# A change to a kernel

A Trainium2 kernel in raw Bass. Each change is traced through the code before it is run; then its result is given, and at the end why.

## The inputs

From the reference program:

~~~python
D_MODEL = 2048
BATCH = 1
SEQ = 512
DEPTH = 1
DEC_BATCH = 8
DEC_SEQ = 4
PAST_LEN = 2048
PAGE_SIZE = 128
HEAD_DIM = 128
MIX_WIDTH = D_MODEL
ATT_WIDTH = MIX_WIDTH // 2
N_ATT_HEADS = ATT_WIDTH // HEAD_DIM
SGU_WIDTH = MIX_WIDTH - ATT_WIDTH
N_SGU_GROUPS = SGU_WIDTH // HEAD_DIM
CHUNK = 128
BRANCHES = ((128, 1), (512, 4), (2048, 16))
ATT_WINDOW = max(w for w, _ in BRANCHES)
BAND = 128
N_KEYS = 128
N_EXPERTS = N_KEYS * N_KEYS
PEER_HEADS = 8
PEER_TOPK = 16
D_QUERY = 256
D_QHALF = D_QUERY // 2
TOK_BLOCK = 128
EPS = 1e-6
IN_SPLITS = (ATT_WIDTH, 2 * ATT_WIDTH, 3 * ATT_WIDTH, 3 * ATT_WIDTH + SGU_WIDTH)
IN_WIDTH = 3 * ATT_WIDTH + 2 * SGU_WIDTH
kernel_name = 'hybrid_dilated_sgu_peer_step'
_drawn_inputs = setup_inputs
def setup_inputs(seed: int = 0) -> dict:
    key = jax.random.key(seed)
    ks = jax.random.split(key, 24)
    f32 = jnp.float32
    def nrm(k, shape, s=1.0):
        return s * jax.random.normal(k, shape, dtype=f32)
    buf = min(ATT_WINDOW, PAST_LEN)
    return {
        'x_prompt': nrm(ks[0], (BATCH, SEQ, D_MODEL)),
        'x_sample': nrm(ks[1], (DEC_BATCH, DEC_SEQ, D_MODEL)),
        'cache_k': nrm(ks[2], (DEPTH, DEC_BATCH, buf, N_ATT_HEADS, HEAD_DIM)),
        'cache_v': nrm(ks[3], (DEPTH, DEC_BATCH, buf, N_ATT_HEADS, HEAD_DIM)),
        'c_prompt': nrm(ks[4], (BATCH, D_MODEL)),
        'c_sample': nrm(ks[5], (DEC_BATCH, D_MODEL)),
        'w_ada': nrm(ks[6], (DEPTH, D_MODEL, 6 * D_MODEL), 0.5 * D_MODEL ** -0.5),
        'b_ada': nrm(ks[7], (DEPTH, 6 * D_MODEL), 0.01),
        'g_norm1': 1.0 + nrm(ks[8], (DEPTH, D_MODEL), 0.02),
        'w_in': nrm(ks[9], (DEPTH, D_MODEL, IN_WIDTH), D_MODEL ** -0.5),
        'ln_v_g': 1.0 + nrm(ks[10], (DEPTH, SGU_WIDTH), 0.02),
        'ln_v_b': nrm(ks[11], (DEPTH, SGU_WIDTH), 0.01),
        'w_spatial': nrm(ks[12], (DEPTH, N_SGU_GROUPS, CHUNK, CHUNK), CHUNK ** -0.5),
        'b_spatial': 1.0 + nrm(ks[13], (DEPTH, N_SGU_GROUPS, CHUNK), 0.02),
        'w_out': nrm(ks[14], (DEPTH, MIX_WIDTH, D_MODEL), MIX_WIDTH ** -0.5),
        'g_norm2': 1.0 + nrm(ks[15], (DEPTH, D_MODEL), 0.02),
        'w_query': nrm(ks[16], (DEPTH, D_MODEL, PEER_HEADS * D_QUERY), D_MODEL ** -0.5),
        'sub_keys': nrm(ks[17], (DEPTH, 2, N_KEYS, D_QHALF), D_QHALF ** -0.5),
        'expert_u': nrm(ks[18], (DEPTH, N_EXPERTS, D_MODEL), D_MODEL ** -0.5),
        'expert_v': nrm(ks[19], (DEPTH, N_EXPERTS, D_MODEL), 0.5),
        'g_final': 1.0 + nrm(ks[20], (D_MODEL,), 0.02),
    }
def setup_inputs(seed=0):
    import zlib
    import numpy as np
    out = dict(_drawn_inputs(seed))
    spreads = {}
    factors = {'b_ada': 3.785,
     'ln_v_g': 2.941,
     'ln_v_b': 5.659,
     'b_spatial': 8.0,
     'g_norm2': 4.566,
     'g_final': 2.86}
    for name, (base, spread) in spreads.items():
        noise = np.random.default_rng([zlib.crc32(name.encode()), seed]).standard_normal(out[name].shape)
        drawn = base * np.exp(spread * noise) if base else spread * noise
        out[name] = jnp.asarray(drawn.astype(out[name].dtype))
    for name, factor in factors.items():
        out[name] = (out[name] * factor).astype(out[name].dtype)
    return out
~~~

## The kernel

This version passes the check below. Parts that the changes do not touch are left out, as marked.

~~~python
import math
from contextlib import ExitStack
import concourse.bass as bass
from concourse import mybir
F32 = mybir.dt.float32
I32 = mybir.dt.int32
U32 = mybir.dt.uint32
ALU = mybir.AluOpType
ACT = mybir.ActivationFunctionType
AX_X = mybir.AxisListType.X
P = 128
D = 2048
KD = D // P
SEQ, NB_P = 512, 4
DECB, DECT = 8, 4
NS = DECB * DECT
NTOK = SEQ + NS
BLOCKS = 5
ROWS = [P] * NB_P + [NS]
H, DH = 8, 128
# ... lines 21 to 27 left out
NKEY = 128
# ... lines 29 to 36 stand in the diff
FAR = 3
NK = CH * P
NKS = NK + NS
GRP = 8
RING = 4
W0 = 0
HT0 = W0 + 2 * KD * NC
MT0 = HT0 + KD * NTOK
Q0 = MT0 + KD * NTOK
# ... lines 46 to 52 stand in the diff
ORDER = (0, NB_P, 1, 2, 3)
# ... lines 54 to 82 left out
def trunk_step(nc, x_prompt, x_sample, cache_k, cache_v, c_prompt, c_sample, w_ada, b_ada, g_norm1, w_in,
# ... lines 84 to 87 left out
    with ctx:
        arena = ctx.enter_context(nc.sbuf_tensor("arena", [P, WORDS], F32))
        ps = ctx.enter_context(nc.psum_tensor("ps", [P, 8, NC], F32))
        mod_dram = nc.dram_tensor("modulation", (1 + DECB, 6 * D), F32, kind="Internal").ap()
        def sem(name):
            return ctx.enter_context(nc.semaphore(name))
        def at(offset, *shape, rows=P):
            n = math.prod(shape)
            v = arena[0:rows, offset:offset + n]
            if len(shape) == 2:
                v = v.rearrange("p (a b) -> p a b", b=shape[1])
            if len(shape) == 3:
                v = v.rearrange("p (a b c) -> p a b c", b=shape[1], c=shape[2])
            return v
        cursor = [C0]
        def const(*shape, rows=P):
            v = at(cursor[0], *shape, rows=rows)
            cursor[0] += math.prod(shape)
            assert cursor[0] <= WORDS
            return v
# ... lines 108 to 115 left out
        v_rows = expert_v.rearrange("l e d -> (l e) d")
# ... lines 117 to 122 stand in the diff
        bias_s = const(NKS)
        bias_new = const(DECB, NS)
# ... lines 125 to 128 left out
        sub_t = const(2, NKEY)
        iota16 = const(TOPK)
        iota_i = const(TOPK).bitcast(I32)
        idx_stage = const(2, GRP).bitcast(I32)
        act_sum = const(2, GRP)
# ... lines 134 to 143 stand in the diff
        x_buf = h_buf = [at(K0 + D * b, D) for b in range(BLOCKS)]
# ... lines 145 to 150 stand in the diff
        wd_in, wd_t = at(Q0 + 4 * AW, G, NS, rows=NS), at(Q0 + 4 * AW + G * NS, G, NS, rows=NS)
        o = HT0
# ... lines 153 to 179 left out
        h2_t = at(MT0, KD, NTOK)
        wq_slot = [at(W0 + KD * NC + s * KD * 256, KD, 256) for s in range(2)]
        o = HT0 + D
        qry_t = [at(o + NTOK * i, NTOK) for i in range(2)]; o += 2 * NTOK
        top_s = at(o, BLOCKS, 2, TOPK); o += BLOCKS * 2 * TOPK
# ... lines 185 to 197 stand in the diff
        gate_all = at(V0 + BLOCKS * SLOTS, BLOCKS, SLOTS)
        sub_in = at(Q0 + 4 * AW + 2 * G * NS, 2, NKEY)
# ... lines 200 to 206 left out
        in_c, in_rows, in_ws, in_wd, in_misc, in_bada = (sem(n) for n in ("in_c", "in_rows", "in_ws", "in_wd", "in_misc", "in_bada"))
        w_loaded = [sem(f"w_loaded{s}") for s in range(2)]
        pool_const = sem("pool_const")
        silu_done = sem("silu_done")
# ... lines 211 to 216 stand in the diff
        tables_done = sem("tables_done")
        norm_ms, norm_rt, norm_h = sem("norm_ms"), sem("norm_rt"), sem("norm_h")
        bank_full, bank_free = sem("bank_full"), sem("bank_free")
# ... lines 220 to 236 left out
        qry_full, qry_free = sem("qry_full"), sem("qry_free")
        sc_full, sc_free = sem("sc_full"), sem("sc_free")
# ... lines 239 to 242 left out
        u_done, v_done = sem("u_done"), sem("v_done")
# ... lines 244 to 250 stand in the diff
        def wait_turn_free(eng, key):
# ... lines 252 to 255 left out
        def turned(ins, key):
            ins.then_inc(turn_full[turn(key)[0] - 5], 1)
# ... lines 258 to 261 left out
        def turn_read(ins, key):
            ins.then_inc(turn_free[turn(key)[0] - 5], 1)
        def wait_turn_read(eng, key):
            bank, n = turn(key)
            eng.wait_ge(turn_free[bank - 5], n + 1)
# ... lines 267 to 274 stand in the diff
        w_query_v = w_query.rearrange("l (k p) n -> p (l k) n", p=P)
        def load_mod(eng, part_of, dst_p, dst_s, s):
            cols = slice(part_of * D, (part_of + 1) * D)
            eng.dma_start(dst_p, mod_dram[0, cols].partition_broadcast(P)).then_inc(s, 16)
            row = mod_dram[1, cols]
            eng.dma_start(dst_s[0:NS, :], bass.AP(row.tensor, row.offset, [[6 * D, DECB], [0, DECT], [1, D]])).then_inc(s, 16)
        block = ctx.enter_context(nc.Block())
        @block.sync
        def _(sp):
            sp.dma_start(c_in[0:1, :], c_prompt).then_inc(in_c, 16)
            sp.dma_start(c_in[1:1 + DECB, :], c_sample).then_inc(in_c, 16)
# ... lines 286 to 305 stand in the diff
                    far = bass.AP(rows.tensor, rows.offset + 512 * c * AW, [[16 * AW, 32], [AW, 4], [1, AW]])
                    sp.dma_start(dst[:, c, :], far).then_inc(s, 16)
                near = rows[PAST - 512:PAST, :].rearrange("(c p) n -> p c n", p=P)
                sp.dma_start(dst[:, FAR:CH, :], near).then_inc(s, 16)
            tile_used(T_OUT - 1)
            def load_keys(b):
                if b >= 2:
                    sp.wait_ge(ss_full, H * (b - 1))
# ... lines 314 to 344 left out
            for q in range(4):
# ... lines 346 to 348 left out
                if q:
                    sp.dma_start(h2[NB_P][r, :], h2[NB_P][0:NS, :]).then_inc(rep_loaded, 16)
        @block.gpsimd
        def _(pool):
            steps = [0]
            def step(ins):
                steps[0] += 1
                ins.then_inc(pool_const, 1)
                pool.wait_ge(pool_const, steps[0])
# ... lines 358 to 366 stand in the diff
            step(nc.gpsimd.iota(tmp_i[1][:, FAR * P:NK].bitcast(I32), pattern=[[-1, 512]], base=512, channel_multiplier=0))
# ... lines 368 to 373 stand in the diff
            v = bias_new.rearrange("p b (k t) -> p b k t", t=DECT)
            step(nc.gpsimd.affine_select(out=v, in_=v, compare_op=ALU.is_equal, fill=NEG, base=0,
                                         pattern=[[1, DECB], [-1, DECB], [0, DECT]], channel_multiplier=0))
            pool.dma_start(ws_in, w_spatial[0].rearrange("g t s -> t g s")).then_inc(in_ws, 16)
            pool.dma_start(ln_g, ln_v_g[0].partition_broadcast(P)).then_inc(in_misc, 16)
            pool.dma_start(ln_b, ln_v_b[0].partition_broadcast(P)).then_inc(in_misc, 16)
# ... lines 380 to 392 left out
            pool.wait_ge(tables_done, 1)
# ... lines 394 to 406 stand in the diff
                    dst = win[b * P:(b + 1) * P, :] if b < NB_P else new
                    pool.dma_start(dst, src[0:ROWS[b], b, :]).then_inc(kv_stored, 16)
            pool.wait_ge(kv_stored, 16 * 2 * BLOCKS)
            pool.wait_ge(ss_full, H * DECB)
            load_mod(pool, 2, gate1_p, gate1_s, gate_loaded)
            pool.wait_ge(os_full, DECB)
            for b in ORDER:
                pool.dma_start(x1[0:ROWS[b], b, :], x_of[b]).then_inc(x1_loaded, 16)
# ... lines 415 to 417 left out
            def gather_groups(src, first, i):
                for par in range(2):
# ... lines 420 to 424 left out
                    for table, slots, loaded, done, ahead in (
                            (u_rows, u_slot, u_loaded, u_done, RING), (v_rows, v_slot, v_loaded, v_done, GRP)):
                        for k in range(GRP):
                            pool.wait_ge(done, n * GRP + k + 1 + ahead - RING)
                            pool.sem_inc(pool_go, 1)
                            nc.gpsimd.indirect_dma_start(
                                out=slots[k % RING], out_offset=None, in_=table,
                                in_offset=bass.IndirectOffsetOnAxis(ap=idx_stage[:, par, k:k + 1], axis=0),
                            ).then_inc(loaded[k % RING], 16)
# ... lines 434 to 439 stand in the diff
            for b in range(1, NB_P):
                with pool.Fori(0, pairs) as i:
# ... lines 442 to 446 left out
        def _(act):
            act.wait_ge(in_c, 32)
            nc.scalar.activation(c_in, c_in, ACT.Silu).then_inc(silu_done, 1)
            def read_turn(key, dst, shape, rows=P):
                bank = wait_turn_full(act, key)
                src = ps[0:rows, bank, 0:math.prod(shape)]
# ... lines 453 to 459 stand in the diff
            read_turn(("wd",), wd_t, (G, NS), rows=NS)
# ... lines 461 to 469 left out
            def read_tile(i, dst, func):
                act.wait_ge(bank_full, i * EV + 1)
                nc.scalar.copy(partial, ps[:, 4, :]).then_inc(bank_free, 1)
                for b in ORDER:
# ... lines 474 to 479 stand in the diff
                act.wait_ge(ln_var, b + 1)
                nc.scalar.activation(stat[0:ROWS[b], 10 + b:11 + b], stat[0:ROWS[b], 10 + b:11 + b], ACT.Sqrt).then_inc(ln_rt, 1)
# ... lines 482 to 496 left out
            for h in range(H):
# ... lines 498 to 503 left out
                for j in range(NB_P):
                    if j == 0 and h:
# ... lines 506 to 511 stand in the diff
            read_turn(("qs",), q_st, (H, NS))
# ... lines 513 to 515 left out
            def turned_keys(b, heads):
                for h in heads:
                    for i in range(2):
                        if i == 0 and b * H + h >= 2:
                            act.wait_ge(ss_full, b * H + h - 1)
# ... lines 521 to 591 left out
            pairs = SLOTS // GRP // 2
# ... lines 593 to 605 left out
        def _(dv):
            chain = [0]
            V = nc.vector
            def link(ins):
                chain[0] += 1
# ... lines 611 to 617 stand in the diff
                for window, dil in WINDOWS[1:]:
# ... lines 619 to 641 left out
            branch_counts(tmp_i[1], dist_s, bias_s, tmp_i[2], tmp_i[3], NKS, P)
# ... lines 643 to 651 stand in the diff
                with dv.Fori(first, end) as i:
                    for s in range(2):
                        dv.wait_ge(ada_full, i * 4 + 2 * s + 1)
                        V.tensor_copy(partial, ps[:, s, :]).then_inc(ada_free, 1)
# ... lines 656 to 662 stand in the diff
                link(V.scalar_tensor_tensor(out=s, in0=mv[:, 0:1], scalar=mv[:, 0:1], in1=mv[:, 1:2], op0=ALU.mult, op1=ALU.add))
                V.tensor_scalar(s, s, EPS, None, ALU.add).then_inc(norm_ms, 1)
                dv.wait_ge(norm_rt, count)
                link(V.reciprocal(s, s))
            for b in range(BLOCKS):
                r = ROWS[b]
                dv.wait_ge(x_loaded[b], 16)
                st = stat[0:r, 16:40]
# ... lines 671 to 682 stand in the diff
                link(V.scalar_tensor_tensor(out=h, in0=x, scalar=stat[0:r, u:u + 1], in1=scale, op0=ALU.mult, op1=ALU.mult))
                V.tensor_tensor(h, h, shift, ALU.add).then_inc(norm_h, 1)
# ... lines 685 to 690 stand in the diff
                g = g_all[0:r, b, :]
                st, mv, sd = stat[0:r, 20:32], stat[0:r, 44:46], stat[0:r, 10 + b:11 + b]
                dv.wait_ge(bank_free, EV + EV + EV_OF[b] + 1)
# ... lines 694 to 696 left out
                V.tensor_scalar(sd, mv[:, 1:2], EPS, None, ALU.add).then_inc(ln_var, 1)
# ... lines 698 to 703 left out
            for b in range(BLOCKS):
                r = ROWS[b]
                bs = bs_p if b < NB_P else bs_s
                for i in range(2):
                    bank = wait_turn_full(dv, ("m", b, i))
                    for g in range(4):
                        cols = slice((4 * i + g) * P, (4 * i + g + 1) * P)
                        ins = V.scalar_tensor_tensor(out=u_all[0:r, b, cols], in0=ps[0:r, bank, g * P:(g + 1) * P],
# ... lines 712 to 827 left out
            wide = [P, BLOCKS, TOPK, TOPK]
            as4 = lambda v: v.rearrange("p b (k a) -> p b k a", a=TOPK)
            for h in range(PH):
                cols = slice(h * TOPK, (h + 1) * TOPK)
                for j in range(2):
                    dv.wait_ge(sc_full, h * 2 + j + 1)
                    top16(lambda b: ps[0:P, 4 + 2 * j, b * NKEY:(b + 1) * NKEY] if b < NB_P else ps[0:NS, 5 + 2 * j, 0:NKEY],
# ... lines 835 to 859 stand in the diff
                s = gate_sum[0:r, 0:n * PH]
                link(V.reduce_sum(s, g, AX_X))
# ... lines 862 to 867 stand in the diff
                    for k in range(GRP):
                        dv.wait_ge(u_loaded[k % RING], (n * 2 + k // RING + 1) * 16)
                        V.tensor_tensor_reduce(out=u_slot[k % RING], in0=u_slot[k % RING], in1=h_rows, scale=1.0, scalar=0.0,
                                               op0=ALU.mult, op1=ALU.add, accum_out=act_sum[:, par, k:k + 1]).then_inc(u_done, 1)
                    dv.wait_ge(gelu_done, n + 1)
                    V.tensor_tensor(coef[:, par, :], act_gelu[:, par, :], gates[:, bass.ds(i * 2 * GRP + par * GRP, GRP)],
                                    ALU.mult).then_inc(coef_done, 1)
            def finish(b):
# ... lines 876 to 881 left out
                link(V.tensor_tensor(acc, acc, gate[0:r, :], ALU.mult))
# ... lines 883 to 889 stand in the diff
                link(V.reciprocal(s, s))
                V.scalar_tensor_tensor(out=x1[0:r, b, :], in0=x1[0:r, b, :], scalar=s, in1=g_fin[0:r, :],
                                       op0=ALU.mult, op1=ALU.mult).then_inc(fin_y, 1)
            pairs = SLOTS // GRP // 2
# ... lines 894 to 907 left out
        def _(pe):
            TT, MM = nc.tensor.transpose, nc.tensor.matmul
# ... lines 910 to 915 stand in the diff
                for src, rows, cols in pieces:
                    ins = TT(ps[0:cols, bank, at_col:at_col + rows], src, ident[0:rows, 0:rows])
                    at_col += rows
                turned(ins, key)
            pe.wait_ge(pool_const, 2)
# ... lines 921 to 927 left out
# ... lines 928 to 972 stand in the diff
                for i in range(2):
                    key = ("m", b, i)
                    bank = wait_turn_free(pe, key)
                    for g in range(4):
                        w = ws_t if b < NB_P else wd_t
                        ins = MM(ps[0:r, bank, g * P:(g + 1) * P], w[0:r, 4 * i + g, 0:r],
                                 g_all[0:r, b, (4 * i + g) * P:(4 * i + g + 1) * P], start=True, stop=True)
                    turned(ins, key)
            for b in range(BLOCKS):
# ... lines 982 to 988 stand in the diff
                turn_many(("q", h), [(q_all[:, b, cols], P, P) for b in range(NB_P)])
# ... lines 990 to 1043 left out
            def batch_values(b):
# ... lines 1045 to 1055 left out
                for g in range(2):
                    for c in range(CH + 1):
                        rows = slice(0, P if c < CH else NS)
                        for j in range(4):
                            cols = slice((4 * g + j) * DH, (4 * g + j + 1) * DH)
                            ins = MM(ps[QUAD * j:QUAD * j + QUAD, 3, g * P:(g + 1) * P], prob_st[rows, c, QUAD * j:QUAD * j + QUAD],
# ... lines 1062 to 1074 left out
                    batch_values(b - 1)
# ... lines 1076 to 1082 stand in the diff
                for g in range(4):
                    turn_many(("h2", b, g), [(h2[b][0:ROWS[b], (4 * g + k) * P:(4 * g + k + 1) * P], ROWS[b], P) for k in range(4)])
            for g in range(4):
# ... lines 1086 to 1115 stand in the diff
                    for k in range(GRP):
                        pe.wait_ge(diag_done, n * GRP + k + 1)
                        pe.wait_ge(v_loaded[k % RING], (n * 2 + k // RING + 1) * 16)
                        for c in range(4):
                            ins = MM(ps[0:rows, bank + c, :], diag[k][:, 0:rows], v_slot[k % RING][:, c * NC:(c + 1) * NC],
                                     start=False, stop=False, skip_group_check=True)
# ... lines 1122 to 1128 stand in the diff
        "ln_v_g", "ln_v_b", "w_spatial", "b_spatial", "w_out", "g_norm2", "w_query", "sub_keys", "expert_u",
# ... lines 1130 to 1147 left out
~~~

## The check

Each version is built for the chip and then run in the instruction-level simulator with its race detector on. The run must end, and the outputs must be finite and agree with the reference within bounds. A version can fail by a data race, a semaphore race, a deadlock, NaN or inf, wrong values, a read of memory that it has not written, or a refusal by the build. The simulator fills memory that was never written with NaN and refuses most reads of bytes that still belong to an earlier tile.

## Change 1, to the kernel above

~~~diff
--- before.py
+++ after.py
@@ -29,8 +29,12 @@
 PH = 8
 TOPK = 16
 SLOTS = PH * TOPK
+HALF = TOPK // 2
+CAND = TOPK + (TOPK - 1) * HALF
 NC = 512
-ADA_T = 6 * D // NC
+FIRST_T = 2 * D // NC
+LATE = (4, 3, 2, 5)
+LATE_T = 4 * D // NC
 IN_T = (3 * AW + 2 * AW) // NC
 OUT_T = D // NC
 CH = 7
@@ -46,7 +50,7 @@
 K0 = Q0 + BLOCKS * AW
 V0 = K0 + BLOCKS * AW
 C0 = V0 + BLOCKS * AW
-WORDS = C0 + 3950
+WORDS = C0 + 3982
 QUAD = 32
 EV = BLOCKS + 1
 EV_OF = [1, 3, 4, 5, 2]
@@ -117,6 +121,7 @@
         ident = const(P)
         c_t = const(KD, QUAD)
         partial = const(NC)
+        ones = const(QUAD)
         sel = const(QUAD)
         delta = const(SEQ)
         count_ln = const(SEQ)
@@ -134,10 +139,9 @@
         act_gelu = const(2, GRP)
         coef = const(2, GRP)
         row_stats = const(BLOCKS, 6 * OUT_T)
-        mod = at(HT0, 6 * D, rows=1 + DECB)
+        mod = at(HT0, 2 * D, rows=1 + DECB)
         c_in = at(K0 + NB_P * D, D, rows=1 + DECB)
-        g1_rows, g2_rows = (at(HT0 + 6 * D + D * i, D, rows=1 + DECB) for i in range(2))
-        assert HT0 + 8 * D <= Q0
+        g1_rows = at(HT0 + 2 * D, D, rows=1 + DECB)
         w_slot = [at(W0 + s * KD * NC, KD, NC) for s in range(2)]
         tmp_i = [at(K0 + 2 * D + 1024 * i, NKS) for i in range(4)]
         scale1_p, shift1_p, scale1_s, shift1_s = (at(MT0 + D * i, D) for i in range(4))
@@ -145,6 +149,10 @@
         h_t = at(HT0, KD, NTOK)
         mix_t = at(MT0, KD, NTOK)
         q_all, k_all, v_all = (at(o, BLOCKS, AW) for o in (Q0, K0, V0))
+        late_mod = at(MT0, 2 * D, rows=1 + DECB)
+        late_bias = arena[QUAD:QUAD + 1, MT0:MT0 + D]
+        g2_rows = at(MT0 + H * NTOK, D, rows=1 + DECB)
+        assert 2 * D <= H * NTOK
         u_all, g_all = k_all, v_all
         ln_g, ln_b = at(Q0, AW), at(Q0 + AW, AW)
         ws_in, ws_t = at(Q0 + 2 * AW, G, P), at(Q0 + 3 * AW, G, P)
@@ -185,13 +193,12 @@
         top_i = at(o, BLOCKS, 2, TOPK).bitcast(U32); o += BLOCKS * 2 * TOPK
         top_f, gate_sum = at(o, BLOCKS, 2, TOPK), at(o, NB_P * PH); o += BLOCKS * 2 * TOPK
         cut = at(o, BLOCKS, NKEY); o += BLOCKS * NKEY
-        cand = at(o, BLOCKS, TOPK * TOPK)
+        cand, cand_cut = at(o, BLOCKS, CAND), at(o + BLOCKS * TOPK * TOPK, BLOCKS, CAND)
         pick = [at(o + i * BLOCKS * TOPK * TOPK, BLOCKS, TOPK * TOPK) for i in range(2)]; o += 2 * BLOCKS * TOPK * TOPK
-        cand_cut = pick[1]
         best_s = at(o, BLOCKS, TOPK); o += BLOCKS * TOPK
         best_j = at(o, BLOCKS, TOPK).bitcast(U32); o += BLOCKS * TOPK
-        best_ab = [at(o + i * BLOCKS * TOPK, BLOCKS, TOPK).bitcast(U32) for i in range(2)]; o += 2 * BLOCKS * TOPK
-        best_abf = [at(o + i * BLOCKS * TOPK, BLOCKS, TOPK) for i in range(2)]; o += 2 * BLOCKS * TOPK
+        best_ab = at(o, 2, BLOCKS * TOPK).bitcast(U32); o += 2 * BLOCKS * TOPK
+        best_abf = at(o, 2, BLOCKS * TOPK); o += 2 * BLOCKS * TOPK
         key_f = [at(o + i * BLOCKS * TOPK, BLOCKS, TOPK) for i in range(2)]; o += 2 * BLOCKS * TOPK
         assert o <= MT0
         idx_all = at(V0, BLOCKS, SLOTS).bitcast(I32)
@@ -211,6 +218,9 @@
         ada_full, ada_free = sem("ada_full"), sem("ada_free")
         mod_ready, mod_stored = sem("mod_ready"), sem("mod_stored")
         mod_loaded = sem("mod_loaded")
+        sel_ready = sem("sel_ready")
+        late_full, late_free = sem("late_full"), sem("late_free")
+        bias_loaded, in_g2, late_scaled, late_stored = (sem(n) for n in ("bias_loaded", "in_g2", "late_scaled", "late_stored"))
         turn_full = [sem(f"turn_full{i}") for i in range(3)]
         turn_free = [sem(f"turn_free{i}") for i in range(3)]
         x_loaded = [sem(f"x_loaded{i}") for i in range(BLOCKS)]
@@ -244,7 +254,7 @@
         pool_go = sem("pool_go")
         idx_copied = sem("idx_copied")
         gelu_done, coef_done, diag_done = sem("gelu_done"), sem("coef_done"), sem("diag_done")
-        zeroed = sem("zeroed")
+        zeroed = [sem(f"zeroed{i}") for i in range(2)]
         fin_x, fin_sq, fin_ms, fin_rt, fin_y, y_stored = (sem(n) for n in ("fin_x", "fin_sq", "fin_ms", "fin_rt", "fin_y", "y_stored"))
         def turn(key):
             return 5 + T[key] % 3, T[key] // 3
@@ -267,8 +277,8 @@
         def tok(b):
             return slice(b * P, b * P + ROWS[b])
         IN_ORDER = [8, 9, 6, 7, 0, 1, 2, 3, 4, 5]
-        A_USES, IN_USES = ADA_T // 2, IN_T // 2
-        T_IN, T_OUT, T_Q = ADA_T, ADA_T + IN_T, ADA_T + IN_T + OUT_T
+        SLOT_USES = (FIRST_T + LATE_T + IN_T) // 2
+        T_OUT, T_Q = IN_T, IN_T + OUT_T
         w_ada_v = w_ada.rearrange("l (k p) n -> p (l k) n", p=P)
         w_in_v = w_in.rearrange("l (k p) n -> p (l k) n", p=P)
         w_out_v = w_out.rearrange("l (k p) n -> p (l k) n", p=P)
@@ -286,20 +296,28 @@
             for b in range(2):
                 sp.dma_start(x_buf[b], x_of[b]).then_inc(x_loaded[b], 16)
             def tile_used(t):
-                if t < T_IN:
-                    sp.wait_ge(ada_full, 2 * t + 1)
-                elif t < T_Q:
-                    sp.wait_ge(bank_full, (t - T_IN + 1) * EV)
+                if t < T_Q:
+                    sp.wait_ge(bank_full, (t + 1) * EV)
                 else:
                     sp.wait_ge(qry_full, 4 * (t - T_Q + 1))
             def load_w(t, dst, src):
-                if t >= 2:
-                    tile_used(t - 2)
+                tile_used(t - 2)
                 sp.dma_start(dst, src).then_inc(w_loaded[t % 2], 16)
-            for n in range(ADA_T):
-                load_w(n, w_slot[n % 2], w_ada_v[:, :, n * NC:(n + 1) * NC])
-            for i, n in enumerate(IN_ORDER):
-                load_w(T_IN + i, w_slot[i % 2], w_in_v[:, :, n * NC:(n + 1) * NC])
+            for n in range(FIRST_T):
+                if n >= 2:
+                    sp.wait_ge(ada_full, 2 * (n - 2) + 1)
+                sp.dma_start(w_slot[n % 2], w_ada_v[:, :, n * NC:(n + 1) * NC]).then_inc(w_loaded[n % 2], 16)
+            for i in range(-1, IN_T - 1):
+                slot = (i + 1) % 2
+                used = (ada_full, 2 * (FIRST_T - 2 + slot) + 1) if i < 1 else (bank_full, i * EV)
+                for n in range(2 * i, 2 * i + 2) if 0 <= i < LATE_T // 2 else ():
+                    cols = slice(LATE[n // 4] * D + n % 4 * NC, LATE[n // 4] * D + (n % 4 + 1) * NC)
+                    sp.wait_ge(*used)
+                    sp.dma_start(w_slot[slot], w_ada_v[:, :, cols]).then_inc(w_loaded[slot], 16)
+                    used = (late_full, 2 * n + 1)
+                sp.wait_ge(*used)
+                cols = slice(IN_ORDER[i + 1] * NC, (IN_ORDER[i + 1] + 1) * NC)
+                sp.dma_start(w_slot[slot], w_in_v[:, :, cols]).then_inc(w_loaded[slot], 16)
             def load_cache(cache, b, dst, s):
                 rows = cache.rearrange("l b s h c -> (l b) s (h c)")[b]
                 for c in range(FAR):
@@ -358,9 +376,8 @@
             step(nc.gpsimd.memset(ident, 0.0))
             step(nc.gpsimd.affine_select(out=ident, in_=ident, compare_op=ALU.not_equal, fill=1.0, base=0,
                                          pattern=[[-1, P]], channel_multiplier=1))
-            pool.dma_start(mod, b_ada[0].partition_broadcast(1 + DECB)).then_inc(in_bada, 16)
+            pool.dma_start(mod, b_ada[0, 0:2 * D].partition_broadcast(1 + DECB)).then_inc(in_bada, 16)
             pool.dma_start(g1_rows, g_norm1[0].partition_broadcast(1 + DECB)).then_inc(in_rows, 16)
-            pool.dma_start(g2_rows, g_norm2[0].partition_broadcast(1 + DECB)).then_inc(in_rows, 16)
             step(nc.gpsimd.iota(tmp_i[0][:, 0:SEQ].bitcast(I32), pattern=[[-1, SEQ]], base=SEQ - P, channel_multiplier=1))
             step(nc.gpsimd.iota(tmp_i[1][:, 0:FAR * P].rearrange("p (m r) -> p m r", r=4).bitcast(I32),
                                 pattern=[[-16, FAR * 32], [-1, 4]], base=PAST, channel_multiplier=0))
@@ -368,6 +385,7 @@
             step(nc.gpsimd.iota(tmp_i[1][:, NK:NKS].rearrange("p (b t) -> p b t", t=DECT).bitcast(I32),
                                 pattern=[[0, DECB], [-1, DECT]], base=0, channel_multiplier=0))
             step(nc.gpsimd.memset(c_t, 0.0))
+            step(nc.gpsimd.memset(ones, 1.0))
             step(nc.gpsimd.iota(iota_i, pattern=[[1, TOPK]], base=0, channel_multiplier=0))
             step(nc.gpsimd.iota(slope_s.bitcast(I32), pattern=[[0, 1]], base=0, channel_multiplier=1))
             step(nc.gpsimd.memset(bias_new, 0.0))
@@ -394,13 +412,34 @@
             wait_turn_full(pool, ("c",))
             for b in range(2, BLOCKS):
                 pool.dma_start(x_buf[b][0:ROWS[b], :], x_of[b]).then_inc(x_loaded[b], 16)
-            pool.wait_ge(mod_ready, 2)
-            pool.dma_start(mod_dram, mod).then_inc(mod_stored, 16)
+            pool.wait_ge(mod_ready, 1)
+            pool.dma_start(mod_dram[:, 0:2 * D], mod).then_inc(mod_stored, 16)
             pool.wait_ge(mod_stored, 16)
             load_mod(pool, 0, shift1_p, shift1_s, mod_loaded)
             load_mod(pool, 1, scale1_p, scale1_s, mod_loaded)
+            def load_bias(j):
+                part = LATE[j]
+                if j:
+                    pool.wait_ge(late_full, 8 * j)
+                pool.dma_start(late_bias, b_ada[0:1, part * D:(part + 1) * D]).then_inc(bias_loaded, 16)
+            def store_part(j):
+                part = LATE[j]
+                pool.wait_ge(late_free, 2 + 8 * (j + 1))
+                if part == 4:
+                    pool.wait_ge(late_scaled, 1)
+                pool.dma_start(mod_dram[:, part * D:(part + 1) * D], late_mod[:, j % 2 * D:(j % 2 + 1) * D]).then_inc(late_stored, 16)
+                pool.wait_ge(late_stored, 16 * (j + 1))
+            pool.wait_ge(norm_h, BLOCKS)
+            load_bias(0)
+            pool.dma_start(g2_rows, g_norm2[0].partition_broadcast(1 + DECB)).then_inc(in_g2, 16)
+            for j in range(2):
+                load_bias(j + 1)
+                store_part(j)
             pool.wait_ge(ln_done, BLOCKS)
             pool.dma_start(sgp, g_all[0:NS, NB_P, :]).then_inc(sgu_stored, 16)
+            load_bias(3)
+            for j in range(2, 4):
+                store_part(j)
             for i, (src, win, new) in enumerate(((k_all, kwp, knp), (v_all, vwp, vnp))):
                 for b in range(BLOCKS):
                     pool.wait_ge(bank_free, EV + (7 + 2 * i) * EV + EV_OF[b] + 1)
@@ -434,6 +473,7 @@
             pairs = SLOTS // GRP // 2
             assert pairs == PH
             pool.wait_ge(sc_full, 2 * PH)
+            pass
             with pool.Fori(0, pairs) as i:
                 pool.wait_ge(head_picked, i + 1)
                 gather_groups(idx_all[:, 0, :], i * 2, i)
@@ -453,7 +493,7 @@
                 if len(shape) == 2:
                     src = src.rearrange("p (a b) -> p a b", b=shape[1])
                 turn_read(nc.scalar.copy(dst, src), key)
-            act.wait_ge(pool_const, 11)
+            act.wait_ge(pool_const, 12)
             read_turn(("c",), c_t[:, :, 0:1 + DECB], (KD, 1 + DECB))
             for i in range(2):
                 read_turn(("ws", i), ws_t[:, 4 * i:4 * i + 4, :], (4, P))
@@ -474,6 +514,15 @@
                     act.wait_ge(bank_full, i * EV + EV_OF[b] + 1)
                     nc.scalar.activation(dst[0:ROWS[b], b, (i % 2) * NC:(i % 2 + 1) * NC], ps[0:ROWS[b], BANK_OF[b], :],
                                          func).then_inc(bank_free, 1)
+                    if i < LATE_T // 2 and b in (1, 2):
+                        n = 2 * i + b - 1
+                        act.wait_ge(late_full, 2 * n + 2)
+                        col = n % 8 * NC
+                        nc.scalar.copy(late_mod[:, col:col + NC], ps[0:1 + DECB, 7, :]).then_inc(late_free, 1)
+                    if i < LATE_T // 2 and b in (NB_P, 1):
+                        n = 2 * i + b % NB_P
+                        act.wait_ge(late_full, 2 * n + 1)
+                        nc.scalar.copy(partial, ps[:, 5, :]).then_inc(late_free, 1)
             for i in range(2):
                 read_tile(i, g_all, ACT.Gelu)
             for b in range(BLOCKS):
@@ -506,6 +555,8 @@
                         act.wait_ge(o_full, h)
                     bank = wait_turn_full(act, ("p", h, j))
                     turn_read(nc.scalar.copy(prob_t[:, j, j * P:SEQ], ps[:, bank, 0:SEQ - j * P]), ("p", h, j))
+                if h == 0:
+                    act.wait_ge(late_stored, 16 * 4)
                 act.wait_ge(o_full, h + 1)
                 nc.scalar.copy(mix_t[:, h, 0:SEQ], ps[:, 4, :]).then_inc(o_free, 1)
             act.wait_ge(kv_stored, 16 * 2 * BLOCKS)
@@ -611,7 +662,11 @@
                 ins.then_inc(dve, 1)
                 dv.wait_ge(dve, chain[0])
             dv.sem_inc(u_done, RING)
-            dv.wait_ge(pool_const, 11)
+            dv.wait_ge(pool_const, 2)
+            for q in range(4):
+                r = slice(NS * q, NS * q + NS)
+                V.tensor_copy(sel[r, :], ident[r, r]).then_inc(sel_ready, 1)
+            dv.wait_ge(pool_const, 12)
             def branch_counts(di, df, c, t, ti, n, rows):
                 di, df, c, t, ti = di[0:rows, 0:n], df[0:rows, 0:n], c[0:rows, 0:n], t[0:rows, 0:n], ti[0:rows, 0:n]
                 link(V.tensor_scalar(c, df, float(WINDOWS[0][0]), None, ALU.is_le))
@@ -643,9 +698,6 @@
             link(V.tensor_scalar(tmp_i[2][:, 0:NKS], dist_s, slope_s, -1.0, ALU.mult, ALU.mult))
             link(V.tensor_tensor(bias_s, bias_s, tmp_i[2][:, 0:NKS], ALU.add))
             link(V.tensor_tensor(bias_new, bias_new, bias_s[:, NK:NKS].unsqueeze(1).broadcast_to([P, DECB, NS]), ALU.add))
-            for q in range(4):
-                r = slice(NS * q, NS * q + NS)
-                link(V.tensor_copy(sel[r, :], ident[r, r]))
             dv.sem_inc(tables_done, 1)
             dv.wait_ge(in_bada, 16)
             def ada_pairs(first, end):
@@ -656,7 +708,7 @@
                         dv.wait_ge(ada_full, i * 4 + 2 * s + 2)
                         m = mod[:, bass.ds((i * 2 + s) * NC, NC)]
                         V.tensor_tensor(m, ps[0:1 + DECB, 2 + s, :], m, ALU.add).then_inc(ada_free, 1)
-            ada_pairs(0, 4)
+            ada_pairs(0, FIRST_T // 4)
             def mean_square(u, count, r, stats):
                 mv, s = stat[0:r, 44:46], stat[0:r, u:u + 1]
                 link(V.bn_aggr(out=mv, in_=stats))
@@ -671,12 +723,11 @@
                 for i in range(4):
                     link(V.bn_stats(out=st[:, 6 * i:6 * i + 6], in_=x_buf[b][0:r, i * NC:(i + 1) * NC]))
                 mean_square(b, b + 1, r, st)
-            ada_pairs(4, ADA_T // 2)
-            dv.wait_ge(ada_free, 4 + 2 * ADA_T)
-            dv.wait_ge(in_rows, 32)
-            for j, gain in ((1, g1_rows), (4, g2_rows)):
-                m = mod[:, j * D:(j + 1) * D]
-                V.scalar_tensor_tensor(out=m, in0=m, scalar=1.0, in1=gain, op0=ALU.add, op1=ALU.mult).then_inc(mod_ready, 1)
+            ada_pairs(FIRST_T // 4, FIRST_T // 2)
+            dv.wait_ge(ada_free, 4 + 2 * FIRST_T)
+            dv.wait_ge(in_rows, 16)
+            m = mod[:, D:2 * D]
+            V.scalar_tensor_tensor(out=m, in0=m, scalar=1.0, in1=g1_rows, op0=ALU.add, op1=ALU.mult).then_inc(mod_ready, 1)
             def modulate(u, x, h, b, scale, shift):
                 r = ROWS[b]
                 x, h, scale, shift = x[0:r, :], h[0:r, :], scale[0:r, :], shift[0:r, :]
@@ -685,6 +736,10 @@
             dv.wait_ge(mod_loaded, 64)
             for b in range(BLOCKS):
                 modulate(b, x_buf[b], h_buf[b], b, *((scale1_p, shift1_p) if b < NB_P else (scale1_s, shift1_s)))
+            dv.wait_ge(in_g2, 16)
+            dv.wait_ge(late_free, 2 + 8)
+            m = late_mod[:, 0:D]
+            V.scalar_tensor_tensor(out=m, in0=m, scalar=1.0, in1=g2_rows, op0=ALU.add, op1=ALU.mult).then_inc(late_scaled, 1)
             dv.wait_ge(in_misc, 16 * (3 + DECB + 1))
             for b in range(BLOCKS):
                 r = ROWS[b]
@@ -835,25 +890,32 @@
                           lambda b: cut[:, b, :], lambda b: top_s[:, b, j, :], lambda b: top_i[:, b, j, :])
                     dv.sem_inc(sc_free, 1)
                 link(V.tensor_copy(top_f, top_i))
-                link(V.tensor_tensor(as4(cand), top_s[:, :, 0, :].unsqueeze(3).broadcast_to(wide),
-                                     top_s[:, :, 1, :].unsqueeze(2).broadcast_to(wide), ALU.add))
+                V.tensor_tensor(cand[:, :, 0:TOPK], top_s[:, :, 0, 0:1].broadcast_to([P, BLOCKS, TOPK]), top_s[:, :, 1, :], ALU.add)
+                rest = [P, BLOCKS, TOPK - 1, HALF]
+                link(V.tensor_tensor(cand[:, :, TOPK:CAND].rearrange("p b (k a) -> p b k a", a=HALF),
+                                     top_s[:, :, 0, 1:TOPK].unsqueeze(3).broadcast_to(rest),
+                                     top_s[:, :, 1, 0:HALF].unsqueeze(2).broadcast_to(rest), ALU.add))
                 top16(lambda b: cand[0:ROWS[b], b, :], lambda b: cand_cut[:, b, :], lambda b: best_s[:, b, :], lambda b: best_j[:, b, :])
                 link(V.tensor_tensor(gate_all[:, :, cols], best_s, best_s[:, :, 0:1].broadcast_to([P, BLOCKS, TOPK]), ALU.subtract))
                 if h == PH - 1:
                     dv.sem_inc(gates_done, 1)
-                link(V.tensor_scalar(best_ab[0], best_j, 4, None, ALU.logical_shift_right))
-                link(V.tensor_scalar(best_ab[1], best_j, TOPK - 1, None, ALU.bitwise_and))
+                j_flat = best_j.rearrange("p b k -> p (b k)")
+                V.tensor_scalar(best_ab[:, 0, :], j_flat, 3, None, ALU.logical_shift_right)
+                link(V.tensor_scalar(best_ab[:, 1, :], j_flat, HALF - 1, None, ALU.bitwise_and))
+                link(V.tensor_copy(best_abf, best_ab))
+                shift = best_ab[:, 0, :].bitcast(F32)
+                link(V.tensor_scalar(shift, best_abf[:, 0, :], 1.0, float(HALF), ALU.is_equal, ALU.mult))
+                link(V.tensor_tensor(best_abf[:, 1, :], best_abf[:, 1, :], shift, ALU.add))
+                link(V.tensor_scalar(best_abf[:, 0, :], best_abf[:, 0, :], -1.0, 0.0, ALU.add, ALU.max))
                 for j in range(2):
-                    link(V.tensor_copy(best_abf[j], best_ab[j]))
-                    link(V.tensor_tensor(as4(pick[j]), best_abf[j].unsqueeze(3).broadcast_to(wide),
+                    best = best_abf[:, j, :].rearrange("p (b k) -> p b k", k=TOPK)
+                    link(V.tensor_tensor(as4(pick[j]), best.unsqueeze(3).broadcast_to(wide),
                                          iota16.unsqueeze(1).unsqueeze(1).broadcast_to(wide), ALU.is_equal))
                     link(V.tensor_tensor(as4(pick[j]), as4(pick[j]), top_f[:, :, j, :].unsqueeze(2).broadcast_to(wide), ALU.mult))
                     link(V.reduce_sum(key_f[j], as4(pick[j]), AX_X))
                 V.scalar_tensor_tensor(out=idx_all[:, :, cols], in0=key_f[0], scalar=float(NKEY), in1=key_f[1],
                                        op0=ALU.mult, op1=ALU.add).then_inc(head_picked, 1)
                 dv.wait_ge(head_picked, h + 1)
-            for half in range(2):
-                V.memset(ps[:, 4 * half:4 * half + 4, :].rearrange("p a n -> p (a n)"), 0.0).then_inc(zeroed, 1)
             dv.wait_ge(gate_exp, 2)
             for r, lo, n in ((P, 0, NB_P), (NS, NB_P, 1)):
                 g = gate_all[0:r, lo:lo + n, :].rearrange("p b (h k) -> p (b h) k", k=TOPK)
@@ -862,6 +924,8 @@
                 link(V.reciprocal(s, s))
                 link(V.tensor_tensor(g, g, s.unsqueeze(2).broadcast_to([r, n * PH, TOPK]), ALU.mult))
             dv.sem_inc(gates_done, 1)
+            V.memset(ps[:, 0:4, :].rearrange("p a n -> p (a n)"), 0.0).then_inc(zeroed[0], 1)
+            V.memset(ps[:, 4:8, :].rearrange("p a n -> p (a n)"), 0.0).then_inc(zeroed[1], 1)
             def groups(h_rows, gates, n0, i):
                 for par in range(2):
                     n = n0 + par
@@ -883,7 +947,7 @@
                 V.tensor_tensor(x1[0:r, b, :], x1[0:r, b, :], acc, ALU.add).then_inc(fin_x, 1)
                 dv.wait_ge(fin_sq, b + 1)
                 if b + 2 < BLOCKS:
-                    V.memset(ps[:, bank:bank + 4, :].rearrange("p a n -> p (a n)"), 0.0).then_inc(zeroed, 1)
+                    V.memset(ps[:, bank:bank + 4, :].rearrange("p a n -> p (a n)"), 0.0).then_inc(zeroed[b % 2], 1)
                 s = stat[0:r, 48 + b:49 + b]
                 V.tensor_scalar(s, s, 1.0 / D, EPS, ALU.mult, ALU.add).then_inc(fin_ms, 1)
                 dv.wait_ge(fin_rt, b + 1)
@@ -910,6 +974,7 @@
             pe.sem_inc(bank_free, EV)
             pe.sem_inc(ada_free, 4)
             pe.sem_inc(v_done, GRP)
+            pe.sem_inc(late_free, 2)
             def turn_many(key, pieces):
                 bank = wait_turn_free(pe, key)
                 at_col = 0
@@ -928,45 +993,69 @@
             turn_many(("sk",), [(sub_in[:, j, :], P, P) for j in range(2)])
             bank, n = turn(("c",))
             pe.wait_ge(turn_free[bank - 5], n + 1)
-            pe.wait_ge(tables_done, 1)
+            pe.wait_ge(sel_ready, 4)
             def quarters(out, lhs, rhs):
                 for k in range(KD):
                     j = k % 4
                     ins = MM(out[QUAD * j:QUAD * j + QUAD], lhs(k), rhs(k), start=(k < 4), stop=(k >= KD - 4))
                 return ins
-            with pe.Fori(0, ADA_T // 2) as i:
+            with pe.Fori(0, FIRST_T // 2) as i:
                 for s in range(2):
                     pe.wait_ge(w_loaded[s], (i + 1) * 16)
                     pe.wait_ge(ada_free, i * 4 + 2 * s + 1)
                     quarters(ps[:, s, :], lambda k: c_t[:, k, :], lambda k: w_slot[s][:, k, :]).then_inc(ada_full, 1)
                     pe.wait_ge(ada_free, i * 4 + 2 * s + 5)
                     MM(ps[0:QUAD, 2 + s, :], sel, partial, start=True, stop=True).then_inc(ada_full, 1)
-            pe.wait_ge(ada_free, 4 + 2 * ADA_T)
+            pe.wait_ge(ada_free, 4 + 2 * FIRST_T)
             for b in range(BLOCKS):
                 pe.wait_ge(norm_h, b + 1)
                 for g in range(4):
                     turn_many(("h", b, g), [(h_buf[b][0:ROWS[b], (4 * g + k) * P:(4 * g + k + 1) * P], ROWS[b], P) for k in range(4)])
-            def project(lhs, first, uses, pairs, tile0):
+            def project(lhs, first, pairs, loads, stride=1, late=None):
                 with pe.Fori(0, pairs) as i:
                     for s in range(2):
-                        pe.wait_ge(w_loaded[s], (i + uses + 1) * 16)
+                        def late_partial(k):
+                            if late is None:
+                                return
+                            n = i * 4 + (4 * late + 2 * s + k)
+                            pe.wait_ge(w_loaded[1 - s], (i * 3 + (FIRST_T // 2 + 3 * late + 1 + s + k)) * 16)
+                            pe.wait_ge(late_free, n * 2 + 1)
+                            quarters(ps[:, 5, :], lambda k: c_t[:, k, :], lambda k: w_slot[1 - s][:, k, :]).then_inc(late_full, 1)
+                        def late_sum(k):
+                            if late is None:
+                                return
+                            n = i * 4 + (4 * late + 2 * s + k)
+                            pe.wait_ge(bias_loaded, (i + late + 1) * 16)
+                            pe.wait_ge(late_free, n * 2 + 3)
+                            MM(ps[0:QUAD, 7, :], sel, partial, start=True, stop=False)
+                            MM(ps[0:QUAD, 7, :], ones[QUAD:QUAD + 1, :], late_bias[:, (2 * s + k) * NC:(2 * s + k + 1) * NC],
+                               start=False, stop=True).then_inc(late_full, 1)
+                        pe.wait_ge(w_loaded[s], (i * stride + loads[s]) * 16)
                         pe.wait_ge(bank_free, (i * 2 + first + s) * EV + 1)
                         quarters(ps[:, 4, :], lambda k: lhs[:, k, tok(NB_P)], lambda k: w_slot[s][:, k, :]).then_inc(bank_full, 1)
                         for b in ORDER:
                             if b == NB_P:
                                 pe.wait_ge(bank_free, (i * 2 + first + s + 1) * EV + 1)
                                 MM(ps[0:NS, BANK_OF[b], :], sel, partial, start=True, stop=True).then_inc(bank_full, 1)
+                                late_partial(0)
                                 continue
                             pe.wait_ge(bank_free, (i * 2 + first + s) * EV + EV_OF[b] + 1)
                             for k in range(KD):
                                 ins = MM(ps[:, BANK_OF[b], :], lhs[:, k, tok(b)], w_slot[s][:, k, :],
                                          start=(k == 0), stop=(k == KD - 1))
                             ins.then_inc(bank_full, 1)
+                            if b == 1:
+                                late_sum(0)
+                                late_partial(1)
+                            if b == 2:
+                                late_sum(1)
             for key in [("h", NB_P, g) for g in range(4)]:
                 bank, n = turn(key)
                 pe.wait_ge(turn_free[bank - 5], n + 1)
-            project(h_t, 0, A_USES, 2, T_IN)
+            first = FIRST_T // 2
+            project(h_t, 0, 2, (first + 1, first + 3), stride=3, late=0)
             pe.wait_ge(bank_free, EV + 4 * EV)
+            pe.wait_ge(late_free, 2 + 2 * 8)
             for b in range(BLOCKS):
                 pe.wait_ge(ln_done, b + 1)
                 r = ROWS[b]
@@ -982,7 +1071,12 @@
                 wait_turn_read(pe, ("m", b, 1))
                 for i in range(2):
                     turn_many(("mt", b, i), [(u_all[0:ROWS[b], b, (4 * i + g) * P:(4 * i + g + 1) * P], ROWS[b], P) for g in range(4)])
-            project(h_t, 4, A_USES + 2, 3, T_IN + 4)
+            for i in range(2):
+                wait_turn_read(pe, ("mt", NB_P, i))
+            wait_turn_read(pe, ("mt", NB_P - 1, 1))
+            project(h_t, 4, 2, (first + 7, first + 9), stride=3, late=2)
+            pe.wait_ge(late_free, 2 + 2 * LATE_T)
+            project(h_t, 8, 1, (SLOT_USES, SLOT_USES))
             pe.wait_ge(bank_free, EV + IN_T * EV)
             def scores(h):
                 cols = slice(h * DH, (h + 1) * DH)
@@ -1076,7 +1170,7 @@
             turn_outputs(DECB - 1)
             wait_turn_read(pe, ("ot", DECB - 1))
             pe.wait_ge(o_free, H)
-            project(mix_t, IN_T, A_USES + IN_USES, OUT_T // 2, T_OUT)
+            project(mix_t, IN_T, OUT_T // 2, (SLOT_USES + 1, SLOT_USES + 1))
             pe.wait_ge(bank_free, EV + (IN_T + OUT_T) * EV)
             for i, b in enumerate(ORDER):
                 pe.wait_ge(norm_h, BLOCKS + i + 1)
@@ -1086,30 +1180,35 @@
                 wait_turn_read(pe, ("h2", ORDER[-1], g))
             pe.sem_inc(qry_free, 5)
             pe.sem_inc(sc_free, 2)
+            def half_queries(w, j, chunks):
+                for k in chunks:
+                    ins = MM(ps[:, 2 * j, :], w[:, k, j * P:(j + 1) * P], h2_t[:, k, 0:SEQ], start=(k == 0), stop=(k == KD - 1))
+                return ins
+            def half_scores(h, j, copies):
+                pe.wait_ge(qry_free, h * 5 + copies)
+                pe.wait_ge(sc_free, h * 2 + j + 1)
+                for b in range(BLOCKS):
+                    out = ps[0:ROWS[b], 4 + 2 * j, b * NKEY:(b + 1) * NKEY] if b < NB_P else ps[0:NS, 5 + 2 * j, 0:NKEY]
+                    ins = MM(out, qry_t[j][:, tok(b)], sub_t[:, j, :], start=True, stop=True)
+                ins.then_inc(sc_full, 1)
             with pe.Fori(0, PH // 2) as i:
                 for s in range(2):
                     h = i * 2 + s
                     w = wq_slot[s]
-                    pe.wait_ge(w_loaded[s], (i + A_USES + IN_USES + OUT_T // 2 + 1) * 16)
+                    pe.wait_ge(w_loaded[s], (i + SLOT_USES + OUT_T // 2 + 1) * 16)
                     pe.wait_ge(qry_free, h * 5 + 1)
                     quarters(ps[:, 1, 0:2 * P], lambda k: h2_t[:, k, SEQ:NTOK], lambda k: w[:, k, :]).then_inc(qry_full, 1)
+                    pe.wait_ge(qry_free, h * 5 + 2)
+                    half_queries(w, 0, range(KD)).then_inc(qry_full, 1)
+                    pe.wait_ge(qry_free, h * 5 + 6)
                     for j in range(2):
-                        pe.wait_ge(qry_free, h * 5 + (2 if j == 0 else 5))
-                        for k in range(KD):
-                            ins = MM(ps[:, 2 * j, :], w[:, k, j * P:(j + 1) * P], h2_t[:, k, 0:SEQ], start=(k == 0), stop=(k == KD - 1))
-                        ins.then_inc(qry_full, 1)
-                        if j == 0:
-                            pe.wait_ge(qry_free, h * 5 + 6)
-                            for jj in range(2):
-                                ins = MM(ps[:, 3, jj * NS:(jj + 1) * NS], partial[:, jj * P:(jj + 1) * P], sel, start=True, stop=True)
-                            ins.then_inc(qry_full, 1)
-                    for j in range(2):
-                        pe.wait_ge(qry_free, h * 5 + (8 if j == 0 else 10))
-                        pe.wait_ge(sc_free, h * 2 + j + 1)
-                        for b in range(BLOCKS):
-                            out = ps[0:ROWS[b], 4 + 2 * j, b * NKEY:(b + 1) * NKEY] if b < NB_P else ps[0:NS, 5 + 2 * j, 0:NKEY]
-                            ins = MM(out, qry_t[j][:, tok(b)], sub_t[:, j, :], start=True, stop=True)
-                        ins.then_inc(sc_full, 1)
+                        ins = MM(ps[:, 3, j * NS:(j + 1) * NS], partial[:, j * P:(j + 1) * P], sel, start=True, stop=True)
+                    ins.then_inc(qry_full, 1)
+                    pe.wait_ge(qry_free, h * 5 + 5)
+                    half_queries(w, 1, range(KD // 4))
+                    half_scores(h, 0, 8)
+                    half_queries(w, 1, range(KD // 4, KD)).then_inc(qry_full, 1)
+                    half_scores(h, 1, 10)
             def groups(n0, bank, rows):
                 for par in range(2):
                     n = n0 + par
@@ -1122,7 +1221,7 @@
                         ins.then_inc(v_done, 1)
             pairs = SLOTS // GRP // 2
             for b in range(BLOCKS):
-                pe.wait_ge(zeroed, 2 if b < 2 else b + 1)
+                pe.wait_ge(zeroed[b % 2], b // 2 + 1)
                 with pe.Fori(0, pairs if b < NB_P else pairs // 4) as i:
                     groups(i * 2 + b * 2 * pairs, 4 * (b % 2), ROWS[b])
 _INS = ["x_prompt", "x_sample", "cache_k", "cache_v", "c_prompt", "c_sample", "w_ada", "b_ada", "g_norm1", "w_in",
~~~

### Trace

1. Hunks in order.
   - Constants: HALF=8, CAND=136, FIRST_T=8, LATE=(4,3,2,5), LATE_T=16, WORDS +32.
   - Buffers: `ones`; `mod` shrinks to 2*D; `late_mod`, `late_bias` and `g2_rows` land in the MT0 region; `cand`, `cand_cut`, `best_ab` and `best_abf` are reshaped.
   - Semaphores: `sel_ready`, `late_full`, `late_free`, `bias_loaded`, `in_g2`, `late_scaled`, `late_stored`; `zeroed` is split in two.
   - SP: late w_ada tiles are interleaved with w_in tiles.
   - Pool: memset of `ones`, `load_bias`, `store_part`.
   - ACT: late evacuations of banks 5 and 7, and a `late_stored` wait at h == 0.
   - DVE: early `sel`, shorter ada loop, late scaling, pruned candidates, moved memsets.
   - PE: `late_partial`, `late_sum`, new `project` counts, `mt` read waits, split queries, new `zeroed` waits.

2. Space. C0 = 16384 + 2*8704 + 15360 = 49152 words, WORDS = 53134, or 212536 bytes. The limit is about 208 KiB (about 212,800 bytes), so it fits by about 300. `ones` is the one new const, 32 words, matching 3950→3982.

3. Slot loads, w_loaded/16. Both slots stand at 4 after FIRST_T.
   - Slot 0: IN0=5, late 2,3 = 6,7, IN2=8, late 6,7 = 9,10, IN4=11, then 12,13, IN6=14, then 15,16, IN8=17.
   - Slot 1: late 0,1 = 5,6, IN1=7, then 8,9, IN3=10, then 11,12, IN5=13, then 14,15, IN7=16, IN9=17.
   - PE `loads` (5,7) with stride 3 give 5,7,8,10; (11,13) give 11,13,14,16; (17,17) closes the list.
   - `late_partial` with late=0: slot 1 at 5,6, slot 0 at 6,7; i=1 gives 8,9 and 9,10. With late=2 it starts at 11,12, then 12,13. All agree.
   - OUT waits 18 and the queries 20, the same values as before (17+1, 17+2+1).

4. Slot overwrites. The IN0 load waits ada_full 13, late 0 waits 15. Late 2 waits bank_full 6, all of tile 0. Late n+1 waits late_full 2n+1, the quarters of n. `load_w` at t=10 waits bank_full 54, tile 8 complete. Parity holds, since T_OUT went from 34 to 10.

5. late_free, primed at 2 by PE. ACT per tile: after NB_P it copies P(2i); after b=1 it copies S(2i), then P(2i+1); after b=2, S(2i+1). PE issues exactly in that order. After P(n) the count is 2n+3, what `late_sum` waits for; `late_partial` waits 2n+1, which is P(n-1). Bank 5 and bank 7 are therefore read before each rewrite. `partial` is rewritten only after a `late_full` or `bank_full` issued behind the `sel` matmul that read it. The Trainium skill says matmuls start and complete in program order.

6. Does the DVE wait `late_free, 2 + 8` starve ACT, which waits `ln_var` after tiles 0 and 1? Those two tiles carry n=0..3, so the count reaches 10 before ACT turns to ln_var. Tile 1's late weights need bank_full 6, already posted by tile 0. No cycle.

7. Bias. PE needs bias_loaded 1 for n=0..3, 2 for 4..7, 3 and 4 afterwards: one part each. `load_bias(1)` waits late_full 8, the sum of n=3, so the row is no longer being read. `load_bias(2)` follows `store_part(0)` and its completion wait; n=8 rewrites columns 0:512 and needs that bias, so the store has ended. `load_bias(3)` follows `store_part(1)`, guarding the upper half. Pool's `ln_done` wait sits between; PE passes the same ln_done before n=8, so nothing circular arises.

8. MT0 overlaps. `scale1_p` and the rest occupy MT0 to MT0+8192 until norm_h 5; pool waits `norm_h, BLOCKS`, and PE's h turns wait it too before any late write. `late_bias` is on partition 32, `late_mod` on 0..8. `g2_rows` starts at MT0+4352, past late_mod's 4096; it is read before DVE's SGU work, which precedes the `mt` turns that presumably fill the upper half of mix_t. The lower half is first written at h == 0 behind `late_stored, 64`.

9. The bias matmul: `ones[QUAD:QUAD+1]` and `late_bias` both start on partition 32, K=1, output rows 0:32. The preceding start=True covers the same bank and quadrant, so it adds. `ones` is ordered through ACT's pool_const 12 and PE's wait for the ("c",) read. Pool steps grow by one, and the `pool_const` waits go 11→12.

10. Banks 5 and 7 are also turn banks. Before the first project, h turns of NB_P are read. The SGU turns wait late_free 18. The last three turns, mt(3,1), mt(4,0), mt(4,1), are waited before the second project, and late_free 34 before the third. BANK_OF is left out; bank 4 is the partial's, and whether NB_P avoids 5 and 7 is unseen.

11. The removed PE `tables_done` wait: PE then needs only `sel`, covered by `sel_ready, 4`, and `c_t`. `partial` comes from DVE through ada_free, after the tables in DVE's order. The tmp_i region stays guarded by pool's own wait.

12. mod_dram: pool reads part 2 after its own late_stored 64. Loads of parts 3, 4 and 5 are in left-out lines, presumably after attention.

13. Candidates. A top-16 pair with row ≥ 1 has (a+1)(b+1) ≤ 16, hence b ≤ 7, so 136 suffice. Decode: j=5 gives 0,5. j=12 gives 1,4; the shift adds 8, so (0,12). j=16 gives 2,0, row 1. j=135 gives 16,7, row 15. `cand_cut` at o+1280 clears cand's 680 words. The unlinked first add is followed by a linked one on the strict-FIFO DVE, whose completion covers it; the same holds for `best_ab`.

14. Queries. qry_full posts keep their order: quarters, half 0, samples, half 1. The count 5h+8 is the third copy of head h; the copier is left out, but the old waits (2 for bank 0, 5 for bank 2) place half 1's copy later, so no cycle shows. The open group in bank 2 is untouched by scores in banks 4 and 5.

15. `zeroed`: b=0..4 wait [0]≥1, [1]≥1, [0]≥2, [1]≥2, [0]≥3, posted by the two memsets and by finish(0), finish(1), finish(2). They match.

16. Weighing. No printed line yields a fault. The riskiest new access is ACT's rewrite of `late_mod` at n=8 while part 4 is stored; it is closed by `pool.wait_ge(late_stored, 16 * (j + 1))` ahead of `load_bias(2)`. What remains open is BANK_OF and the left-out mod_dram loads. The forecast is a pass.

Verdict before the run: it passes the check (chance of passing: 83 in 100).

### Result

The version passed the check.

## Why change 1 passed

A near version was refused by the build:

~~~text
ValueError: I-373 (InstMemset): outs[0], tensor 'ps', is in PSUM, which the Pool engine (nc.gpsimd) cannot read or write, and the compiler refuses it. Issue this instruction on nc.vector or nc.scalar, or give it a tensor in SBUF
  line 1239, in kernel: trunk_step(nc, *args)
  line 368, in trunk_step: @block.gpsimd
  line 473, in _: nc.gpsimd.memset(ps[:, 0:4, :].rearrange("p a n -> p (a n)"), 0.0).then_inc(zeroed[0], 1)
~~~

From that version to this one (the hunks that bear on the fault; 8 others are left out):

~~~diff
--- before.py
+++ after.py
@@ -471,5 +474,5 @@
             assert pairs == PH
             pool.wait_ge(sc_full, 2 * PH)
-            nc.gpsimd.memset(ps[:, 0:4, :].rearrange("p a n -> p (a n)"), 0.0).then_inc(zeroed[0], 1)
+            pass
             with pool.Fori(0, pairs) as i:
                 pool.wait_ge(head_picked, i + 1)
@@ -920,4 +925,5 @@
                 link(V.tensor_tensor(g, g, s.unsqueeze(2).broadcast_to([r, n * PH, TOPK]), ALU.mult))
             dv.sem_inc(gates_done, 1)
+            V.memset(ps[:, 0:4, :].rearrange("p a n -> p (a n)"), 0.0).then_inc(zeroed[0], 1)
             V.memset(ps[:, 4:8, :].rearrange("p a n -> p (a n)"), 0.0).then_inc(zeroed[1], 1)
             def groups(h_rows, gates, n0, i):
~~~

The place tied to the near run is the clearing of banks 0 to 3 before the PE accumulates there with `start=False`. The near version put it on Pool, and the message names `InstMemset` with `outs[0]` in tensor `ps`, which `nc.gpsimd` cannot read or write. The Trainium skill's PSUM page gives the same rule. This version has `pass` there and issues `V.memset(ps[:, 0:4, :]...)` with `zeroed[0]` on `nc.vector`, which may write F32 to PSUM.

Its order also holds. The DVE has passed `sc_full` 16 (8 heads times 2). The last `half_scores` posts that only after `qry_free` 7*5+10 = 45, which is the 5 primed plus 5 for each of 8 heads, so the query banks have been evacuated. The PE then waits `zeroed[b % 2]` at 1, 1, 2, 2, 3, matching two first memsets and those of `finish` for b = 0, 1, 2.

Eight other hunks between the near version and this one are not printed; the refusal came first, so the near version's form of them was not run. In this version one bias row is reused, guarded by `pool.wait_ge(late_full, 8 * j)` before each refill and `bias_loaded` before each use. The pass rests on these orders in the simulator and proves nothing further about the chip.

The trace in hindsight. The forecast was right. Steps 3 to 7 and 15 decided it: slot loads, `late_free` counts, the bias waits and the `zeroed` targets all recount as stated. Step 1 listed the moved memsets under DVE, but the trace never asked whether that engine may write PSUM or what orders them after the query copies; step 15 counted `zeroed` only. Step 8 (upper half of mix_t, "presumably"), step 10 (BANK_OF), step 12 (loads of parts 3, 4 and 5) and step 14 (the copier) rested on left-out lines. The pass settles these for the simulator.

To carry over. When a PSUM clear is moved between engine blocks, check that its new engine can write PSUM, then which wait orders it after the last reader of those banks and whether each per-bank-set count meets its consumer's wait.
